# A change to a kernel

A Trainium2 kernel in raw Bass. Each change is traced through the code before it is run; then its result is given, and at the end why.

## The inputs

From the reference program:

~~~python
D_MODEL = 1024
BATCH = 1
SEQ = 256
DEPTH = 1
GDN_HEADS = 4
GDN_HEAD_DIM = 128
GDN_WIDTH = GDN_HEADS * GDN_HEAD_DIM
CONV_WIDTH = 4
CHUNK = 64
SWA_HEADS = 8
SWA_HEAD_DIM = 64
SWA_WIDTH = SWA_HEADS * SWA_HEAD_DIM
DILATED_CONFIGS = ((128, 1), (512, 4), (2048, 16))
BAND_BLOCK = 128
MIX_WIDTH = GDN_WIDTH + SWA_WIDTH
IN_SIZES = (3 * GDN_WIDTH, GDN_WIDTH, GDN_HEADS, GDN_HEADS, SWA_WIDTH, SWA_WIDTH, SWA_WIDTH)
IN_COLS = sum(IN_SIZES)
IN_SPLITS = tuple(int(c) for c in np.cumsum(IN_SIZES)[:-1])
D_FF = 2816
FFN_CONV_WIDTH = 3
RMS_EPS = 1e-6
L2_EPS = 1e-6
DEPTH_2 = 2
N_MIXERS = 2
N_LAYERS_A = (DEPTH_2 + 1) // 2
N_LAYERS_B = DEPTH_2 // 2
A_HEADS = 8
A_HEAD_DIM = 64
A_V_DIM = 2 * A_HEAD_DIM
Q_BLOCK = 128
T5_BUCKETS = 32
T5_MAX_DIST = 1024
B_HEADS = 16
B_HEAD_DIM = D_MODEL // B_HEADS
LEFT_CHUNKS = 8
BAND = (LEFT_CHUNKS + 1) * CHUNK
MAX_REL = 256
N_EXPERTS = 16
N_GROUPS = 4
E_PER_GROUP = N_EXPERTS // N_GROUPS
TOPK_GROUPS = 1
TOP_K = 2
def setup_inputs(seed=0):
    out = dict(first_inputs(seed))
    for name, value in second_inputs(seed + 1).items():
        if name != "x":
            out[name + "_2"] = value
    return out
def setup_inputs(seed=0):
    import zlib
    import numpy as np
    out = dict(_drawn_inputs(seed))
    spreads = {}
    factors = {'norm_mix_g_2': 5.085,
     'a_q_gain_2': 3.217,
     'a_k_gain_2': 3.998,
     'a_subln_g_2': 3.554,
     'b_q_gain_2': 8.0,
     'b_k_gain_2': 8.0,
     'b_rel_bias_2': 4.99}
    for name, (base, spread) in spreads.items():
        noise = np.random.default_rng([zlib.crc32(name.encode()), seed]).standard_normal(out[name].shape)
        drawn = base * np.exp(spread * noise) if base else spread * noise
        out[name] = __import__('jax').numpy.asarray(drawn.astype(out[name].dtype))
    for name, factor in factors.items():
        out[name] = (out[name] * factor).astype(out[name].dtype)
    return out
~~~

## The kernel

This version passes the check below. Parts that the changes do not touch are left out, as marked.

~~~python
from contextlib import ExitStack
import numpy as np
import concourse.bass as bass
from concourse import mybir
P = 128
S = 256
T = S // P
D = 1024
KC = D // P
HALF = 512
RING = 6
AHEAD = 4
CONST_DMAS = 5
UNITW = 1024
# ... lines 15 to 38 left out
C_ONES = 128
# ... lines 40 to 51 left out
V_MIX = 24
V_FFN = 40
# ... lines 54 to 57 left out
V_FCONV = V_CONV + 48
# ... lines 59 to 112 left out
def build_program(nc, a, out):
    ctx = ExitStack()
    with ctx:
        def sb(name, shape, dt=F32):
            return ctx.enter_context(nc.sbuf_tensor(name, shape, dt))
        def sem(name):
            return ctx.enter_context(nc.semaphore(name))
        wraw = sb("wraw", [P, RING, UNITW])
        whi = sb("whi", [P, RING, UNITW], F32R)
        wlo = sb("wlo", [P, RING, UNITW], F32R)
        a_hi = sb("a_hi", [P, KC, S], F32R)
        a_lo = sb("a_lo", [P, KC, S], F32R)
# ... lines 125 to 128 left out
        sw = sb("sw", [P, 2, KC, 16])
        sw_r = sb("sw_r", [P, 2, KC, 32], F32R)
        x = sb("x_res", [P, T, D])
        hn = sb("hn", [P, T, D])
# ... lines 133 to 135 left out
        mrow = sb("mrow", [P, 2, D])
        mcol = sb("mcol", [P, 32])
        silc = sb("silc", [P, KC])
        sm = sb("sm", [P, 640])
        work = sb("work", [P, 17444])
        psum = [ctx.enter_context(nc.psum_tensor(f"bank{n}", [P, 512], F32)) for n in range(8)]
        def view(of, at, shape):
            n = int(np.prod(shape))
            v = of[:, at:at + n]
# ... lines 145 to 149 left out
        def wk(at, *shape):
            return view(work, at, shape)
        mflat = mrow[:, :, :].rearrange("p a b -> p (a b)")
        def mk(at, *shape):
            return view(mflat, at, shape)
        full = wk(0, KC, S)
# ... lines 156 to 175 left out
        ada_dve_in = wk(2048, 3, UNITW)
        slot_full = wk(0, KC, P)
        sg = wk(1024, F_EXP)
        hid = wk(1536, F_EXP)
        o_f = wk(2048, D)
        sel = wk(3072, T, P)
        sel_s = wk(3328, T, P)
        fg = wk(6144, 2, S + 2)
# ... lines 184 to 192 stand in the diff
        k_t = wk(8192, KC, S)
        toe = wk(10240, B_H, S)
        sq = wk(14336, T, HALF)
        b2_sc = wk(15360, 4, 384)
        b2_pt = wk(2048, 2, 384)
        small_t = [mflat[0:32, 0:S], work[0:32, 6660:6660 + S]]
        ident = con[:, C_ID:C_ID + P]
        ones = con[:, C_ONES:C_ONES + P]
# ... lines 201 to 204 left out
        M_CC = 8
# ... lines 206 to 214 left out
        M_GT = 508
        M_RC = 556
        M_GC4 = 564
        M_GM = 568
        M_CN = 576
        M_OT = 592
        M_RT = 288
        M_PT = 496
        const_in = sem("const_in")
        first_in = sem("first_in")
        x_in = sem("x_in")
        ada_row_in = sem("ada_row_in")
        raw_in = [sem(f"raw_in{n}") for n in range(RING)]
        w_hi_done, w_lo_done, w_used = sem("w_hi_done"), sem("w_lo_done"), sem("w_used")
        small_hi, small_lo = sem("small_hi"), sem("small_lo")
        nrm_sq, nrm_rs, nrm_inv, hn_done = sem("nrm_sq"), sem("nrm_rs"), sem("nrm_inv"), sem("hn_done")
        tr_done, full_done = sem("tr_done"), sem("full_done")
        a_hi_done, a_lo_done = sem("a_hi_done"), sem("a_lo_done")
        x_done, x_tmp = sem("x_done"), sem("x_tmp")
        y_done = sem("y_done")
# ... lines 235 to 267 left out
            sem("o_lo_done"), sem("sel_s_done"), sem("selt_ps"), sem("selt_done"))
        inv_done = sem("inv_done")
        sct_ps, pt_fixed = sem("sct_ps"), sem("pt_fixed")
        rt_log = sem("rt_log")
# ... lines 272 to 283 stand in the diff
            c, i, m = u
            return per * (c + k) if i is None else per * m * i + per * (c + k)
        def load_unit(sp, u, src, dst=None):
            c, i, m = u
# ... lines 288 to 290 left out
            dst = wraw[:, slot, :] if dst is None else dst(wraw[:, slot, :])
            sp.dma_start(dst, src).then_inc(raw_in[slot], 16)
        def split_hi(act, u):
            c, i, m = u
            slot = c % RING
            act.wait_ge(raw_in[slot], 16 * (c // RING + 1) if i is None else 16 * (m // RING) * i + 16 * (c // RING + 1))
# ... lines 297 to 306 left out
        def products(out_ap, terms, first, last):
            for n, (l, r) in enumerate(terms):
                mm = nc.tensor.matmul(out_ap, l, r, start=first and n == 0, stop=last and n == len(terms) - 1)
            return mm
        def unit_transposed(pe, u, out_ap):
            slot = u[0] % RING
            wait_lo(pe, u)
            for k in range(KC):
                h, l = whi[:, slot, k * P:(k + 1) * P], wlo[:, slot, k * P:(k + 1) * P]
                mm = products(out_ap, [(h, a_hi[:, k, :]), (h, a_lo[:, k, :]), (l, a_hi[:, k, :])],
                              k == 0, k == KC - 1)
            mm.then_inc(w_used, 1)
        def unit_rows(pe, u, lhs_hi, lhs_lo, banks, first, last):
            slot = u[0] % RING
            wait_lo(pe, u)
            for t in range(T):
                lh, ll = lhs_hi[:, t * P:(t + 1) * P], lhs_lo[:, t * P:(t + 1) * P]
                for half in range(2):
                    cols = slice(half * HALF, (half + 1) * HALF)
                    h, l = whi[:, slot, cols], wlo[:, slot, cols]
                    mm = products(banks[t * 2 + half][:, :], [(lh, h), (lh, l), (ll, h)], first, last)
            mm.then_inc(w_used, 1)
        def unit_columns(pe, u, part, banks):
            slot = u[0] % RING
            wait_lo(pe, u)
            for kk in range(2):
                k = 2 * part + kk
                h, l = whi[:, slot, kk * HALF:(kk + 1) * HALF], wlo[:, slot, kk * HALF:(kk + 1) * HALF]
                for t in range(T):
                    lh, ll = a_hi[:, k, t * P:(t + 1) * P], a_lo[:, k, t * P:(t + 1) * P]
                    mm = products(banks[t][:, :], [(lh, h), (lh, l), (ll, h)], k == 0, k == KC - 1)
            mm.then_inc(w_used, 1)
        def src_transposed(w, col):
            return w[:, col:col + P].rearrange("(k p) n -> p k n", p=P)
        def as_k(dst):
            return dst.rearrange("p (k n) -> p k n", k=KC)
        def as_2(dst):
            return dst.rearrange("p (k n) -> p k n", k=2)
        def src_columns(w, part, col):
            return w[part * 256:(part + 1) * 256, col:col + HALF].rearrange("(k p) n -> p k n", p=P)
        def rms(act, ready, value, signal, dst, src, n, width):
            act.wait_ge(ready, value)
            nc.scalar.activation(sm[:, dst:dst + n], sm[:, src:src + n], ACT.Sqrt, bias=sm[:, M_EPS:M_EPS + 1],
                                 scale=1.0 / width).then_inc(signal, 1)
        def invert(dve, signal, value, dst, n):
            dve.wait_ge(signal, value)
            nc.vector.reciprocal(sm[:, dst:dst + n], sm[:, dst:dst + n]).then_inc(inv_done, 1)
# ... lines 354 to 356 left out
        def norm_act(act, n, xs, last=False):
            for t in range(T):
                if xs:
                    act.wait_ge(x_done, xs - (X_W if n != 3 else T) // T * (T - 1 - t))
# ... lines 361 to 412 left out
        X_W = 4
        X_AT = {"wout": X_W, "ffn": 2 * X_W, "lnf": 2 * X_W + 2}
# ... lines 415 to 430 left out
        def attention_pe(pe, ph):
# ... lines 432 to 435 left out
            for i in range(units + 2):
                if i < units:
                    for m in range(maps):
# ... lines 439 to 442 left out
                        at = (n % 2) * 64
# ... lines 444 to 494 left out
        def attention_dve(dve, ph, link):
# ... lines 496 to 498 left out
            for i in range(units + 3):
                if i < units:
                    for m in range(maps):
# ... lines 502 to 508 left out
                        if ph == 0:
                            slope = 2.0 ** (-8.0 * (n + 1) / SWA_H)
                            nc.vector.scalar_tensor_tensor(out=s, in0=con[:, C_DIST:C_DIST + 384], scalar=-8.0 * slope,
                                                           in1=bank[:, 0:384], op0=ALU.mult,
                                                           op1=ALU.add).then_inc(sc_read, 1)
                            dve.wait_ge(sc_read, m0 + n + 1)
                        else:
                            bias = toe[:, i, :]
                            link(nc.vector.tensor_tensor(s[:, 0:P], bank[:, 0:P], bias[:, P:S], ALU.add))
                            nc.vector.tensor_tensor(s[:, P:P + S], bank[:, P:P + S], bias, ALU.add).then_inc(sc_read, 1)
# ... lines 519 to 554 left out
                if i >= 3:
                    n = i - 3
                    w = att_value(ph, n)[1]
                    at = 512 + n * w if ph == 0 else n * w
# ... lines 559 to 561 left out
                    if ph == 1:
                        nc.vector.tensor_copy(hn[:, :, at:at + w], src).then_inc(att_y, 1)
# ... lines 564 to 567 left out
        def load_ada_dve(eng, j, k, i):
            rows = slice(k * P, (k + 1) * P) if i is None else bass.ds(P * i + k * P, P)
            eng.dma_start(ada_dve_in[:, j, :], a["ada_w_2"][0][rows, (3 + j) * D:(4 + j) * D]
                          ).then_inc(ada_dve_ld[j], 16)
        def lin(c, i, m):
            return c if i is None else m * i + c
        def step_pe(pe, s, i, m, first=False):
            up = up_unit(U_FFN, s)
            bank = psum[s % 2]
            if s >= 2:
                pe.wait_ge(mul_f, lin(s - 1, i, m // 3))
# ... lines 579 to 582 left out
        def down_pe(pe, s, i, m, first=False, last=False):
            pe.wait_ge(he_l, lin(s + 1, i, m // 3))
            unit_rows(pe, (down_unit(U_FFN, s, FF_STEPS), i, m), he_hi[:, s % 2, :], he_lo[:, s % 2, :], psum[4:8],
                      first, last)
        def hidden_act(act, s, i, m, split):
            k, sw_ = s % 2, m // 3
            act.wait_ge(w_used, lin(up_unit(U_FFN, s) + 1, i, m))
            if s >= 2:
                act.wait_ge(conv_f, lin(3 * (s - 1), i, 3 * sw_))
            nc.scalar.activation(fg[:, k, 2:2 + S], psum[s % 2][:, 0:S], ACT.Copy).then_inc(gate_in, 1)
            split(0)
            act.wait_ge(conv_f, lin(3 * (s + 1), i, 3 * sw_))
            nc.scalar.activation(fa[:, k, :], fb[:, k, :], ACT.Silu).then_inc(sil_f, 1)
            split(1)
            act.wait_ge(mul_f, lin(s + 1, i, sw_))
            nc.scalar.activation(he_hi[:, k, :], fc[:, k, :], ACT.Copy).then_inc(he_h, 1)
            split(2)
        def hidden_dve(dve, s, i, m, split):
            k, sw_ = s % 2, m // 3
            dve.wait_ge(gate_in, lin(s + 1, i, sw_))
            for j in range(3):
                at = V_FCONV + 3 * s + j
# ... lines 605 to 608 left out
                else:
                    dve.wait_ge(conv_f, lin(3 * s + j, i, 3 * sw_))
# ... lines 611 to 614 left out
            dve.wait_ge(sil_f, lin(s + 1, i, sw_))
            nc.vector.tensor_tensor(fc[:, k, :], fa[:, k, :], psum[s % 2][:, S:2 * S], ALU.mult).then_inc(mul_f, 1)
            split(1)
            dve.wait_ge(he_h, lin(s + 1, i, sw_))
# ... lines 619 to 635 left out
        def slots_pe(pe, l, p, i):
            pe.wait_ge(sel_done, cnt_slots(l, p, i, 1, 1))
            if i is not None or l or p:
                pe.wait_ge(x_done, scattered(l, p, i, -4 if p else 0))
                pe.wait_ge(slot_f, cnt_slots(l, p, i, 1, 0))
            for b in range(2):
                for k in range(4):
                    for t in range(T):
                        mm = nc.tensor.matmul(psum[6 + b][:, k * P:(k + 1) * P],
                                              hn[:, t, (4 * b + k) * P:(4 * b + k + 1) * P], sel[:, t, :],
                                              start=t == 0, stop=t == T - 1)
                mm.then_inc(slot_ps, 1)
            if i is not None or l or p:
                pe.wait_ge(selt_done, cnt(l, p, i, 1, -1 if p else 0))
            for t in range(T):
                mm = nc.tensor.matmul(psum[3][:, 0:4], sel[:, t, :], sm[:, M_RC + 4 * t:M_RC + 4 * t + 4],
                                      start=t == 0, stop=t == T - 1)
            mm.then_inc(slot_ps, 1)
# ... lines 654 to 659 left out
        def scatter_pe(pe, l, p, i, tiles):
# ... lines 661 to 663 left out
            for t in tiles:
                if t == 0:
                    pe.wait_ge(slot_f, cnt_slots(l, p, i, 1, 1))
                else:
                    pe.wait_ge(x_done, scattered(l, p, i, -2))
# ... lines 669 to 671 left out
        def expert_columns(pe, u, part, bank):
            slot = u[0] % RING
            wait_lo(pe, u)
            for kk in range(2):
# ... lines 676 to 678 left out
                mm = products(bank[:, :], [(lh, h_), (lh, l_), (ll, h_)], k == 0, k == KC - 1)
            mm.then_inc(w_used, 1)
# ... lines 681 to 688 left out
        def pass_pe(pe, l, p, i):
            pe.wait_ge(slot_lo, cnt_slots(l, p, i, 2, 2))
            for kind, e in PASS_ORDER:
# ... lines 692 to 704 left out
                for j in range(4):
                    u = pass_u(l, p, i, at_unit[kind, e] + j)
                    if kind == "down":
                        slot = u[0] % RING
                        wait_lo(pe, u)
                        for half in range(2):
# ... lines 711 to 713 left out
                            mm = products(psum[4 + half][:, :], [(lh, h_), (lh, l_), (ll, h_)], e == 0 and j == 0,
                                          e == PER_GROUP - 1 and j == 3)
                        mm.then_inc(w_used, 1)
# ... lines 717 to 745 left out
        def sel_dve(dve, l, p, i, dst, signal, value):
            iota = con[:, C_IOTA:C_IOTA + P]
            for t in range(T):
                at = M_PT + 6 * t + p
                where = sm[:, at:at + 1] if i is None else sm[:, bass.ds(i + at, 1)]
                ins = nc.vector.tensor_scalar(dst[:, t, :], iota, where, None, ALU.is_equal)
            ins.then_inc(signal, 1)
        def select(dve, l, p, i):
            if l or p:
                dve.wait_ge(slot_ps, cnt_slots(l, p, i, 3, 0))
            for t in range(T):
                at = M_GT + 24 * t + 4 * p
# ... lines 758 to 760 left out
        def out_dve(dve, l, p, i):
            dve.wait_ge(w_used, lin(U_MOE[l] + PASS_UNITS * p, i, PASS_UNITS))
            for half in range(2):
                nc.vector.tensor_tensor(o_f[:, half * HALF:(half + 1) * HALF], psum[4 + half][:, :],
                                        mrow[:, 1, half * HALF:(half + 1) * HALF], ALU.mult).then_inc(o_done, 1)
# ... lines 766 to 781 left out
        def scatter_dve(dve, l, p, i, t):
            for half in range(2):
                dve.wait_ge(sct_ps, cnt(l, p, i, 4, 2 * t + half - 3))
                xs = x[:, t, half * HALF:(half + 1) * HALF]
                nc.vector.tensor_tensor(xs, xs, psum[6 + half][:, :], ALU.add).then_inc(x_done, 1)
# ... lines 787 to 872 left out
        def _(sp):
# ... lines 874 to 888 left out
            sp.dma_start(row[:, :], a["rows"].to_broadcast([P, R_END])).then_inc(const_in, 16)
# ... lines 890 to 903 left out
            def ffn_loads(s, i):
                up = up_unit(U_FFN, s)
                m = 6
                if i is None:
                    cols = slice(s * P, (s + 1) * P)
                    rows = slice((s - 1) * P, s * P)
                else:
                    cols = bass.ds(2 * P * i + s * P, P)
                    rows = bass.ds(2 * P * i + (s - 1) * P, P)
                load_unit(sp, (up - 1, i, m), wg[:, cols].rearrange("(k p) n -> p k n", p=P), as_k)
                load_unit(sp, (up, i, m), wu[:, cols].rearrange("(k p) n -> p k n", p=P), as_k)
                if s > 0:
                    load_unit(sp, (up + 1, i, m), wd[rows, :])
            ffn_loads(0, None)
            with sp.Fori(0, (FF_STEPS - 2) // 2) as i:
# ... lines 919 to 922 left out
            for l in range(2):
                wqkv = a[("a_w_qkv_2", "b_w_qkv_2")[l]][0]
                def qkv_loads(cg):
                    for j in range(4):
                        load_unit(sp, (U_QKV[l] + 4 * cg + j, None, 0), src_columns(wqkv, j, cg * HALF), as_2)
# ... lines 928 to 932 left out
                for h in range(heads):
                    if l == 0:
                        src = bass.AP(skew_a.tensor, h * P * 512 + 127, [[511, P], [1, S]])
                    else:
                        src = bass.AP(skew_b.tensor, h * P * 513 + 128, [[512, P], [1, S]])
# ... lines 938 to 942 left out
                def pass_loads(p, i, group, wg=wg, wu=wu, wd=wd, base=U_MOE[l]):
                    def rows(w, per, at, n):
                        if isinstance(group, int):
                            return w[group * PER_GROUP * per + at:group * PER_GROUP * per + at + n]
                        return w[bass.ds(group * (PER_GROUP * per) + at, n)]
                    u = base + PASS_UNITS * p
                    for kind, e in PASS_ORDER:
                        for j in range(4):
                            if kind == "down":
                                load_unit(sp, (u, i, PASS_UNITS), rows(wd, F_EXP, e * F_EXP + j * P, P))
                            else:
                                w = wg if kind == "gate" else wu
                                load_unit(sp, (u, i, PASS_UNITS),
                                          rows(w, D, e * D + j * 256, 256).rearrange("(k p) n -> p k n", p=P), as_2)
                            u += 1
                pass_loads(0, None, 0)
                with sp.Fori(0, GROUPS - 1) as i:
# ... lines 960 to 969 left out
            for t in range(T):
                sp.wait_ge(x_done, X_AT["moe", 1])
                sp.dma_start(out[0, t * P:(t + 1) * P, :], x[:, t, :]).then_inc(out_done, 16)
            sp.wait_ge(out_done, 16 * T)
        @block.gpsimd
# ... lines 975 to 1045 stand in the diff
            pe.wait_ge(first_in, 16 * 2)
            def small_products(which, bank):
                for k in range(KC):
                    w_ = sw_r[:, which, k, :]
                    mm = products(bank[0:32, 0:S], [(w_, a_hi[:, k, :]), (w_, a_lo[:, k, :])], k == 0, k == KC - 1)
                mm.then_inc(small_ps, 1)
            def small_turn(which, bank):
                for t in range(T):
                    mm = nc.tensor.matmul(bank[:, 16 * t:16 * t + 16], small_t[which][:, t * P:(t + 1) * P],
                                          con[0:32, C_STACK:C_STACK + N_EXP], start=True, stop=True)
                return mm
# ... lines 1057 to 1087 left out
            for c in range(2):
                for h in range(GDN_H):
                    mm = nc.tensor.matmul(psum[4 + c][:, h * P:(h + 1) * P], gbm[:, 4 * c + h, :], triu, start=True,
                                          stop=True)
                mm.then_inc(g_ps, 1)
            pe.wait_ge(sq_done, 1)
            for b in range(4):
                nc.tensor.matmul(psum[b][:, :], ones, sq_t[:, 2 * b:2 * b + 2, :], start=True, stop=True
# ... lines 1096 to 1108 left out
            for c in range(2):
                cols = slice(c * P, (c + 1) * P)
                for h in range(GDN_H):
                    k = qkv_t[:, 4 + h, cols]
                    mm = nc.tensor.matmul(psum[c][:, h * P:(h + 1) * P], k, k, start=True, stop=True)
                mm.then_inc(kk_ps, 1)
            for c in range(2):
                cols = slice(c * P, (c + 1) * P)
                for h in range(GDN_H):
                    mm = nc.tensor.matmul(psum[2 + c][:, h * P:(h + 1) * P], qkv_t[:, 4 + h, cols],
                                          qkv_t[:, h, cols], start=True, stop=True)
                mm.then_inc(kk_ps, 1)
# ... lines 1121 to 1126 left out
            for n in range(1, len(LEVELS)):
                for c in range(2):
# ... lines 1129 to 1131 left out
                    for h in range(GDN_H):
                        mm = nc.tensor.matmul(psum[b0][:, h * P:(h + 1) * P], mb[c][:, h, :], ym[c][:, h, :],
                                              start=True, stop=True)
                    mm.then_inc(n_ps, 1)
                for c in range(2):
                    b0 = 3 * c
                    pe.wait_ge(n_copied, 2 * (n - 1) + c + 1)
                    for h in range(GDN_H):
                        mm = nc.tensor.matmul(psum[b0 + 1][:, h * P:(h + 1) * P], xm[c][:, h, :], nm[c][:, h, :],
                                              start=True, stop=True)
                    for h in range(GDN_H):
                        mm = nc.tensor.matmul(psum[b0 + 2][:, h * P:(h + 1) * P], nm[c][:, h, :], xm[c][:, h, :],
                                              start=True, stop=True)
                    mm.then_inc(xyn_ps, 1)
            lv = 2 * (len(LEVELS) - 1)
            def heads(bank, l, r, signal):
                for h in range(GDN_H):
                    mm = nc.tensor.matmul(bank[:, h * P:(h + 1) * P], l(h), r(h), start=True, stop=True)
                mm.then_inc(signal, 1)
# ... lines 1151 to 1166 left out
            def square(u0):
                for k in range(KC):
                    unit_rows(pe, (u0 + k, None, 0), a_hi[:, k, :], a_lo[:, k, :], psum[4:8], k == 0, k == KC - 1)
# ... lines 1170 to 1173 left out
            pe.wait_ge(x_done, X_AT["wout"])
            step_pe(pe, 1, None, 0, first=True)
            step_pe(pe, 2, None, 0)
            with pe.Fori(0, (FF_STEPS - 4) // 2) as i:
                step_pe(pe, 3, i, 6)
                step_pe(pe, 4, i, 6)
            step_pe(pe, FF_STEPS - 1, None, 0)
# ... lines 1181 to 1191 stand in the diff
            down_pe(pe, FF_STEPS - 1, None, 0, last=True)
# ... lines 1193 to 1200 stand in the diff
                turn_pe(pe, turn, hn_done, 2 * (3 + 2 * l))
                turn_ready(pe, turn)
                def qk_turn(cg):
                    n = 4 * l + cg
                    if cg == 0:
# ... lines 1206 to 1241 left out
                nc.tensor.matmul(psum[3][:, 4:8], ones, g0, start=False, stop=True)
                nc.tensor.matmul(psum[3][:, 8:12], ones, g0, start=True, stop=False)
                nc.tensor.matmul(psum[3][:, 8:12], ones, g1, start=False, stop=True).then_inc(rank_ps, 1)
                slots_pe(pe, l, 0, None)
                pass_pe(pe, l, 0, None)
                with pe.Fori(0, GROUPS - 2) as i:
                    pass_pe(pe, l, 1, i)
                pass_pe(pe, l, GROUPS - 1, None)
                pe.wait_ge(table_done, TABLES * (l + 1))
                over = pe.value_load(ints[0:1, 0:1], min_val=0, max_val=1)
                with pe.If(over > 0):
                    pass_pe(pe, l, GROUPS, None)
                with pe.If(over < 1):
# ... lines 1255 to 1261 stand in the diff
                scatter_pe(pe, l, PASSES, None, (0, 1))
        @block.scalar
        def _(act):
            nxt = [0]
# ... lines 1266 to 1269 left out
            def small_split():
                act.wait_ge(const_in, 16 * CONST_DMAS)
                nc.scalar.activation(sw_r[:, :, :, 0:16], sw[:, :, :, :], ACT.Copy).then_inc(small_hi, 1)
                nc.scalar.activation(silc[:, :], vec[:, V_C:V_C + 8], ACT.Silu).then_inc(sil_c, 1)
# ... lines 1274 to 1326 left out
            for b in range(4):
                act.wait_ge(l2_ps, b + 1)
                dst = rs_t[:, 2 * b:2 * b + 2, :]
# ... lines 1330 to 1334 left out
            for b in range(4):
                dst = rs_t[:, 2 * b:2 * b + 2, :]
                act.wait_ge(act_chain, 2 + b)
                nc.scalar.activation(dst, dst, ACT.Exp, scale=-0.5).then_inc(l2_rs, 1)
# ... lines 1339 to 1361 left out
            act.wait_ge(x_done, X_AT["wout"])
# ... lines 1363 to 1365 left out
            def ada_loads(k, i):
                for j in range(3):
                    act.wait_ge(ada_dve_acc, lin(3 * (k - 1) + j + 1, i, 3))
# ... lines 1369 to 1385 left out
            for l in range(2):
# ... lines 1387 to 1396 left out
                for cg in range(6):
# ... lines 1398 to 1401 left out
                    for t in range(T):
                        if cg < 4:
                            if (cg >= 2) and t == 0:
                                act.wait_ge(qkt_ps, 2 * (g - 2) + 2)
                            dst = qk_n[:, cg % 2, t, :]
                        else:
                            dst = vtok[:, t, (cg - 4) * HALF:(cg - 3) * HALF]
                        nc.scalar.activation(dst, psum[2 * (cg % 2) + t][:, :], ACT.Copy).then_inc(qk_evac, 1)
# ... lines 1410 to 1423 left out
                act.wait_ge(rt_log, l + 1)
# ... lines 1425 to 1435 left out
                with act.If(over < 1):
                    for s_, n in ((w_hi_done, PASS_UNITS), (o_hi_done, 2), (selt_done, 1), (gate_c, 1), (slot_f, 1),
                                  (slot_hi, 2), (silu_m, PER_GROUP), (hid_hi, PER_GROUP)):
                        act.drain().then_inc(s_, n)
# ... lines 1440 to 1445 left out
        def _(dve):
# ... lines 1447 to 1469 left out
            for n in range(N_G_A):
                splits(n + 1 + AHEAD)
                dve.wait_ge(g_evac, n + 1)
                for j in range(4):
# ... lines 1474 to 1477 left out
                    else:
                        ins = nc.vector.scalar_tensor_tensor(out=qkv_t[:, n, :], in0=src, scalar=w,
                                                             in1=qkv_t[:, n, :], op0=ALU.mult, op1=ALU.add)
# ... lines 1481 to 1490 left out
            def cs(at):
                return sm[:, at:at + 8].rearrange("p (t n) -> p t n", t=T)
            link(nc.vector.tensor_tensor(cs(M_Z), lg[:, :, 4:8],
                                         row[:, R_DT:R_DT + 4].unsqueeze(1).to_broadcast([P, T, 4]), ALU.add))
# ... lines 1495 to 1497 left out
            link(nc.vector.tensor_scalar(sm[:, M_EB:M_EB + 8], sm[:, M_EB:M_EB + 8], 1.0, None, ALU.add))
            link(nc.vector.reciprocal(sm[:, M_BETA:M_BETA + 8], sm[:, M_EB:M_EB + 8]))
            dve.wait_ge(gate_ln, 1)
            link(nc.vector.scalar_tensor_tensor(out=sm[:, M_G:M_G + 8], in0=sm[:, M_Z:M_Z + 8], scalar=0.0,
                                                in1=sm[:, M_LN:M_LN + 8], op0=ALU.max, op1=ALU.add))
            nc.vector.scalar_tensor_tensor(out=cs(M_G), in0=cs(M_G), scalar=-1.0,
                                           in1=sm[:, M_EA:M_EA + 4].unsqueeze(1).to_broadcast([P, T, 4]),
# ... lines 1505 to 1534 left out
                                        ).then_inc(vtr_done, 1)
            dve.wait_ge(dec_exp, 5)
            dve.wait_ge(vtr_ps, 3)
            nc.vector.tensor_tensor(kdec, by_head(4), bc(M_EKL, 4, P), ALU.mult).then_inc(vtr_done, 1)
            lev = lambda n: con[:, C_LEV + n * P:C_LEV + (n + 1) * P].unsqueeze(1).to_broadcast([P, GDN_H, P])
# ... lines 1540 to 1545 stand in the diff
            for c in range(2):
                link(nc.vector.tensor_tensor(dect[c], dect[c], triu.unsqueeze(1).to_broadcast([P, GDN_H, P]),
                                             ALU.mult))
                dve.wait_ge(kk_ps, 3 + c)
                nc.vector.tensor_tensor(aqk[c], by_head(2 + c), dect[c], ALU.mult).then_inc(kk_done, 1)
            eye = ident.unsqueeze(1).to_broadcast([P, GDN_H, P])
# ... lines 1552 to 1575 left out
            def out_norm(c, o):
                tmp = bv[c]
                link(nc.vector.tensor_tensor(tmp, o, o, ALU.mult))
                nc.vector.tensor_reduce(sm[:, M_OS + 4 * c:M_OS + 4 * c + 4], tmp, AX.X, ALU.add).then_inc(os_done, 1)
# ... lines 1580 to 1585 left out
            link(nc.vector.tensor_tensor(osc[1], osc[1], by_head(4), ALU.add))
# ... lines 1587 to 1595 left out
            for k in range(KC):
                splits(U_WOUT + k + 1 + AHEAD)
            def add_to_x(done_units):
                dve.wait_ge(w_used, done_units)
                for n in range(4):
                    xs = x[:, n // 2, (n % 2) * HALF:(n % 2 + 1) * HALF]
                    nc.vector.tensor_tensor(xs, xs, psum[4 + n][:, :], ALU.add).then_inc(x_done, 1)
            def add_gated(done_units, g, count):
                dve.wait_ge(w_used, done_units)
                dve.wait_ge(mod_rows, 4 * (count + 1))
                for n in range(4):
                    cols = slice((n % 2) * HALF, (n % 2 + 1) * HALF)
                    nc.vector.tensor_tensor(hn[:, n // 2, cols], psum[4 + n][:, :], mrow[:, g, cols], ALU.mult
                                            ).then_inc(x_tmp, 1)
                for n in range(4):
                    cols = slice((n % 2) * HALF, (n % 2 + 1) * HALF)
                    xs = x[:, n // 2, cols]
                    dve.wait_ge(x_tmp, 4 * count + n + 1)
                    nc.vector.tensor_tensor(xs, xs, hn[:, n // 2, cols], ALU.add).then_inc(x_done, 1)
# ... lines 1615 to 1620 left out
            def ffn_step(s_):
                hidden_dve(dve, s_, None, 0, lambda j: splits(min(nxt[0] + 1, U_QKV[0] + AHEAD)))
            for s_ in range(3):
                ffn_step(s_)
            def ada_dve(k, i, js):
                for j in js:
                    dve.wait_ge(ada_dve_ld[j], lin(16 * (k + 1), i, 16))
# ... lines 1628 to 1637 stand in the diff
                hidden_dve(dve, 3, i, 6, lambda j: split_lo(dve, (nxt[0] + j, i, 6)))
                ada_dve(1, i, (0, 1))
                hidden_dve(dve, 4, i, 6, lambda j: split_lo(dve, (nxt[0] + 3 + j, i, 6)))
                ada_dve(1, i, (2,))
            nxt[0] += 6 * n
            for s_ in range(3 + 2 * n, FF_STEPS):
                ffn_step(s_)
# ... lines 1645 to 1647 left out
            for t in range(T):
                nc.vector.scalar_tensor_tensor(out=x[:, t, :], in0=x[:, t, :], scalar=sm[:, M_RS + t:M_RS + t + 1],
                                               in1=row[:, R_LNF:R_LNF + D], op0=ALU.mult,
                                               op1=ALU.mult).then_inc(x_done, 1)
            for n in range(2):
                nc.vector.tensor_tensor_reduce(fa[:, n, 0:64],
                                               row[:, R_LAM + 128 * n:R_LAM + 128 * n + 64],
                                               row[:, R_LAM + 128 * n + 64:R_LAM + 128 * n + 128], 1.0, 0.0,
                                               ALU.mult, ALU.add,
# ... lines 1657 to 1662 left out
            def modulation(l):
                dve.wait_ge(mod_ps, 5 * l + 1)
                for n in range(4):
                    src = psum[0][:, 8 * n:8 * n + 8]
                    if n % 2 == 0:
                        at = (V_MIX if n == 0 else V_FFN) + 8 * l
                        ins = nc.vector.scalar_tensor_tensor(out=mcol[:, 8 * n:8 * n + 8], in0=src, scalar=1.0,
                                                             in1=vec[:, at:at + 8], op0=ALU.add, op1=ALU.mult)
# ... lines 1671 to 1676 left out
            for l in range(2):
# ... lines 1678 to 1682 left out
                def qk_back(cg):
                    dst = q_t if cg < 2 else k_t
                    gain = vec[:, V_QK + 2 * l + cg // 2:V_QK + 2 * l + cg // 2 + 1]
                    for b in range(2):
                        dve.wait_ge(qkt_ps, 2 * (4 * l + cg) + b + 1)
                        k0 = 4 * (cg % 2) + 2 * b
                        nc.vector.tensor_scalar(dst[:, k0:k0 + 2, :],
                                                psum[4 + b][:, :].rearrange("p (a b) -> p a b", a=2), gain, None,
                                                ALU.mult).then_inc(qkt_done, 2)
                for cg in range(6):
# ... lines 1693 to 1698 left out
                    if cg < 4:
                        g = 4 * l + cg
                        dve.wait_ge(qk_sq, g + 1)
                        nc.vector.tensor_reduce(sm[:, M_QS:M_QS + 16],
                                                sq[:, :, :].rearrange("p t (h d) -> p (t h) d", d=64), AX.X, ALU.add
# ... lines 1704 to 1709 left out
                if l == 0:
# ... lines 1711 to 1713 left out
                    nc.vector.tensor_reduce(sm[:, M_OS:M_OS + 16], tmp.rearrange("p t (h d) -> p (t h) d", d=P), AX.X,
                                            ALU.add).then_inc(os_done, 1)
# ... lines 1716 to 1737 left out
                nc.vector.tensor_copy(sm[:, sg_:sg_ + 32], psum[1][:, 0:32]).then_inc(rt_log, 1)
# ... lines 1739 to 1741 left out
                s_ = ra
# ... lines 1743 to 1800 left out
                nc.vector.tensor_scalar(pt3[:, :, 4:5], pt3[:, :, 4:5], -1.0, None, ALU.add).then_inc(table_done, 1)
# ... lines 1802 to 1817 left out
                with dve.If(over < 1):
                    for s_, n in ((w_lo_done, PASS_UNITS), (o_done, 2), (sel_s_done, 1), (o_lo_done, 2),
                                  (x_done, 4), (sel_done, 1), (slot_lo, 2), (hid_done, PER_GROUP),
                                  (hid_lo, PER_GROUP)):
                        dve.drain().then_inc(s_, n)
# ... lines 1823 to 1835 left out
def kernel(**inputs):
# ... lines 1837 to 1848 left out
    rows = [f["ln_f"], f["a_log"][0], f["dt_bias"][0], f["router_bias_2"], f["a_lambda_2"][0].reshape(-1)]
# ... lines 1850 to 1860 left out
~~~

## The check

Each version is built for the chip and then run in the instruction-level simulator with its race detector on. The run must end, and the outputs must be finite and agree with the reference within bounds. A version can fail by a data race, a semaphore race, a deadlock, NaN or inf, wrong values, a read of memory that it has not written, or a refusal by the build. The simulator fills memory that was never written with NaN and refuses most reads of bytes that still belong to an earlier tile.

## Change 1, to the kernel above

~~~diff
--- before.py
+++ after.py
@@ -184,9 +184,10 @@
         fa = wk(6660, 2, S)
         fb = wk(7172, 2, S)
         fc = wk(7684, 2, S)
-        ada_in = [wk(8196, UNITW), wk(9220, UNITW), wk(5120, UNITW)]
-        ada_p = wk(10244, UNITW)
-        acc = wk(11268, 6 * D)
+        ada_sum = [wk(13348, D), wk(12288, D)]
+        ada_in = [wk(14372, 2, D), wk(13312, 2, HALF)]
+        ada_part = [[wk(n, D) for n in (8196, 9220, 10244, 5120, 14336, 15360)],
+                    [wk(4096 + n * D, D) for n in range(6)]]
         qk_n = wk(2048, 2, T, HALF)
         vtok = wk(4096, T, D)
         q_t = wk(6144, KC, S)
@@ -272,12 +273,14 @@
         small_ps, small_copied = sem("small_ps"), sem("small_copied")
         sil_c = sem("sil_c")
         ada_zero, ada_c, ada_mul, ada_acc = sem("ada_zero"), sem("ada_c"), sem("ada_mul"), sem("ada_acc")
-        ada_ld = [sem(f"ada_ld{n}") for n in range(3)]
+        ada_ld = [sem(f"ada_ld{n}") for n in range(2)]
+        ada_spilled, ada_part_in = sem("ada_spilled"), sem("ada_part_in")
         ada_dve_ld = [sem(f"ada_dve_ld{n}") for n in range(3)]
         ada_dve_acc = sem("ada_dve_acc")
         mod_ps, mod_done, mod_rows = sem("mod_ps"), sem("mod_done"), sem("mod_rows")
         out_done = sem("out_done")
         scratch = nc.dram_tensor("t5_by_distance", [A_H, 512], F32, kind="Internal").ap()
+        ada_spill = nc.dram_tensor("ada_parts", [9, P, D], F32, kind="Internal").ap()
         skew_a = nc.dram_tensor("t5_rows", [A_H, P, 512], F32, kind="Internal").ap()
         skew_b = nc.dram_tensor("rel_rows", [B_H, P, 513], F32, kind="Internal").ap()
         def val(k, u, per=1):
@@ -975,71 +978,97 @@
         def _(pool):
             nc.gpsimd.memset(cin[:, :, 0:3], 0.0).then_inc(pads_zero, 1)
             nc.gpsimd.memset(sm[:, M_EPS:M_EPS + 1], EPS).then_inc(pads_zero, 1)
-            def ada(l):
-                parts = 3 if l == 0 else 6
-                slots = 3 if l == 0 else 2
-                pool.wait_ge(hn_free_sem(l)[0], hn_free_sem(l)[1])
-                if l == 0:
-                    pool.wait_ge(sil_c, 1)
-                nc.gpsimd.memset(acc, 0.0).then_inc(ada_zero, 1)
-                pool.wait_ge(ada_zero, l + 1)
-                nc.gpsimd.dma_start(acc[0:1, :], a["ada_b_2"][l:l + 1, :]).then_inc(ada_row_in, 16)
+            def rows_in(dst, l, j):
+                nc.gpsimd.dma_start(dst[0:1, :], a["ada_b_2"][l:l + 1, j * D:(j + 1) * D]).then_inc(ada_row_in, 16)
+            ld, pc, cc_n, zeros, rows_n, parts = [0], [0], [0], [0], [0], [0]
+            def ada(l, j):
                 w = a["ada_w_2"][l]
-                def rows(k, i):
-                    return slice(k * P, (k + 1) * P) if i is None else bass.ds(P * i + k * P, P)
-                def load(j, k=0, i=None):
-                    k, j = k + j // parts, j % parts
-                    nc.gpsimd.dma_start(ada_in[j % slots], w[rows(k, i), j * D:(j + 1) * D]
-                                        ).then_inc(ada_ld[j % slots], 16)
-                for j in range(slots):
-                    load(j)
-                pool.wait_ge(ada_row_in, 16 * (l + 1))
+                total, slots = ada_sum[l], ada_in[l]
+                width = D if l == 0 else HALF
+                rounds = KC // 2 if l == 0 else KC
+                if parts[0]:
+                    pool.wait_ge(ada_spilled, 16 * parts[0])
+                nc.gpsimd.memset(total, 0.0).then_inc(ada_zero, 1)
+                zeros[0] += 1
+                pool.wait_ge(ada_zero, zeros[0])
+                rows_in(total, l, j)
+                rows_n[0] += 1
+                def load(s_, k, i):
+                    if l == 0:
+                        r = slice((2 * k + s_) * P, (2 * k + s_ + 1) * P) if i is None else \
+                            bass.ds(2 * P * i + (2 * k + s_) * P, P)
+                        c = j * D
+                    else:
+                        r = slice(k * P, (k + 1) * P) if i is None else bass.ds(P * i + k * P, P)
+                        c = j * D + s_ * HALF
+                    nc.gpsimd.dma_start(slots[:, s_, :], w[r, c:c + width]).then_inc(ada_ld[s_], 16)
                 def pieces(k, i):
-                    cc = silc[:, k:k + 1] if i is None else silc[:, bass.ds(i + k, 1)]
-                    nc.gpsimd.tensor_copy(sm[:, M_CC:M_CC + 1], cc).then_inc(ada_c, 1)
-                    more = k < KC - 1 or i is not None
-                    done = 3 * KC * l + parts * k
-                    loads = KC * l + parts // slots * k
-                    for j in range(parts):
-                        pool.wait_ge(ada_ld[j % slots], lin(16 * (loads + j // slots + 1), i, 16 * parts // slots))
-                        if done + j > 0:
-                            pool.wait_ge(ada_acc, lin(done + j, i, parts))
-                        if j == 0:
-                            pool.wait_ge(ada_c, lin(KC * l + k + 1, i, 1))
-                        nc.gpsimd.tensor_tensor(ada_p, ada_in[j % slots],
-                                                sm[:, M_CC:M_CC + 1].to_broadcast([P, UNITW]),
+                    for s_ in range(2):
+                        if l == 0 or s_ == 0:
+                            chunk, per = (2 * k + s_, 2) if l == 0 else (k, 1)
+                            cc = silc[:, chunk:chunk + 1] if i is None else silc[:, bass.ds(per * i + chunk, 1)]
+                            nc.gpsimd.tensor_copy(sm[:, M_CC:M_CC + 1], cc).then_inc(ada_c, 1)
+                            pool.wait_ge(ada_c, lin(cc_n[0] + chunk + 1, i, per))
+                        pool.wait_ge(ada_ld[s_], lin(16 * (ld[0] + k + 1), i, 16))
+                        nc.gpsimd.tensor_tensor(slots[:, s_, :], slots[:, s_, :],
+                                                sm[:, M_CC:M_CC + 1].to_broadcast([P, width]),
                                                 ALU.mult).then_inc(ada_mul, 1)
-                        pool.wait_ge(ada_mul, lin(done + j + 1, i, parts))
-                        if more or j + slots < parts:
-                            load(j + slots, k, i)
-                        nc.gpsimd.tensor_tensor(acc[:, j * D:(j + 1) * D], acc[:, j * D:(j + 1) * D], ada_p,
-                                                ALU.add).then_inc(ada_acc, 1)
-                if l == 0:
-                    pieces(0, None)
-                    with pool.Fori(0, KC - 2) as i:
-                        pieces(1, i)
-                else:
-                    with pool.Fori(0, KC - 1) as i:
-                        pieces(0, i)
-                pieces(KC - 1, None)
-            def hn_free_sem(l):
-                return (x_done, X_AT["wout"]) if l == 0 else (x_done, X_AT["wo", 0])
+                        n = pc[0] + 2 * k + s_ + 1
+                        pool.wait_ge(ada_mul, lin(n, i, 2))
+                        dst = total if l == 0 else total[:, s_ * HALF:(s_ + 1) * HALF]
+                        nc.gpsimd.tensor_tensor(dst, dst, slots[:, s_, :], ALU.add).then_inc(ada_acc, 1)
+                        pool.wait_ge(ada_acc, lin(n, i, 2))
+                        if i is not None or k < rounds - 1:
+                            load(s_, k + 1, i)
+                load(0, 0, None)
+                load(1, 0, None)
+                pool.wait_ge(ada_row_in, 16 * rows_n[0])
+                with pool.Fori(0, rounds - 1) as i:
+                    pieces(0, i)
+                pieces(rounds - 1, None)
+                ld[0] += rounds
+                pc[0] += 2 * rounds
+                cc_n[0] += KC
+                nc.gpsimd.dma_start(ada_spill[parts[0]], total).then_inc(ada_spilled, 16)
+                parts[0] += 1
+            def bring_back(l, first, n):
+                pool.wait_ge(ada_spilled, 16 * parts[0])
+                for j in range(n):
+                    nc.gpsimd.dma_start(ada_part[l][j], ada_spill[first + j]).then_inc(ada_part_in, 16)
+            pool.wait_ge(sil_c, 1)
+            ada(0, 0)
+            ada(0, 1)
             pool.wait_ge(vb_evac, 1)
             nc.gpsimd.dma_start(skew_b, bass.AP(a["b_rel_bias_2"].tensor, 0, [[513, B_H], [0, P], [1, 513]])
                                 ).then_inc(skew_out, 16)
             pool.wait_ge(t5_out, 16)
             nc.gpsimd.dma_start(skew_a, bass.AP(scratch.tensor, 0, [[512, A_H], [0, P], [1, 512]])
                                 ).then_inc(skew_out, 16)
+            ada(0, 2)
             pool.wait_ge(y_done, 2)
             pool.wait_ge(att_y, SWA_H)
             nc.gpsimd.memset(fg[:, :, 0:2], 0.0).then_inc(pads_zero, 1)
-            ada(0)
+            pool.wait_ge(x_done, X_AT["wout"])
+            for j in range(3, 6):
+                nc.gpsimd.memset(ada_part[0][j], 0.0).then_inc(ada_zero, 1)
+                zeros[0] += 1
+            pool.wait_ge(ada_zero, zeros[0])
+            for j in range(3, 6):
+                rows_in(ada_part[0][j], 0, j)
+                rows_n[0] += 1
+            bring_back(0, 0, 3)
             def toe_mask(l):
                 heads = A_H if l == 0 else B_H
                 pool.wait_ge(toe_in, 16 * A_H if l == 0 else 16 * (A_H + B_H))
                 nc.gpsimd.memset(toe[0:64, 0:heads, S - 64:S], -1e30).then_inc(toe_done, 1)
+            for j in range(4):
+                ada(1, j)
             toe_mask(0)
-            ada(1)
+            for j in range(4, 6):
+                ada(1, j)
+            pool.wait_ge(x_done, X_AT["wo", 0])
+            pool.wait_ge(rt_log, 1)
+            bring_back(1, 3, 6)
             toe_mask(1)
         @block.tensor
         def _(pe):
@@ -1181,11 +1210,11 @@
             def mod_columns(l):
                 for n, part in enumerate((1, 0, 4, 3)):
                     for k in range(KC):
-                        at = part * D + k * P
-                        mm = nc.tensor.matmul(psum[0][:, n * 8 + k:n * 8 + k + 1], acc[:, at:at + P], ones[:, 0:1],
+                        mm = nc.tensor.matmul(psum[0][:, n * 8 + k:n * 8 + k + 1],
+                                              ada_part[l][part][:, k * P:(k + 1) * P], ones[:, 0:1],
                                               start=True, stop=True)
                 mm.then_inc(mod_ps, 1)
-            pe.wait_ge(ada_acc, 3 * KC)
+            pe.wait_ge(ada_part_in, 16 * 3)
             pe.wait_ge(ada_dve_acc, 3 * KC)
             pe.wait_ge(mul_f, FF_STEPS - 1)
             mod_columns(0)
@@ -1193,8 +1222,7 @@
             for l in range(2):
                 pe.wait_ge(x_done, X_AT["ffn"] if l == 0 else X_AT["moe", 0])
                 for n in range(4):
-                    at = (2 + 3 * (n // 2)) * D + (n % 2) * HALF
-                    nc.tensor.matmul(psum[4 + n][:, :], ones, acc[:, at:at + HALF], start=True,
+                    nc.tensor.matmul(psum[4 + n][:, :], ones, ada_part[l][2 + 3 * (n // 2)][:, (n % 2) * HALF:(n % 2 + 1) * HALF], start=True,
                                      stop=True).then_inc(mod_ps, 1)
                 turn = 3 + 3 * l
                 pe.wait_ge(mod_done, 5 * (l + 1))
@@ -1255,7 +1283,7 @@
                     for s_, n in ((w_used, PASS_UNITS), (slot_ps, 3), (hid_ps, PER_GROUP), (selt_ps, 1), (sct_ps, 4)):
                         pe.drain().then_inc(s_, n)
                 if l == 0:
-                    pe.wait_ge(ada_acc, 9 * KC)
+                    pe.wait_ge(ada_part_in, 16 * 9)
                     pe.wait_ge(silu_m, PER_GROUP * PASSES)
                     mod_columns(1)
                 sel_t_pe(pe, l, PASSES, None)
@@ -1540,6 +1568,7 @@
             for c in range(2):
                 link(nc.vector.tensor_tensor(dec[c], dec[c], bc(M_BETA + 4 * c, 4, P), ALU.mult))
                 dve.wait_ge(kk_ps, c + 1)
+                dve.wait_ge(ada_spilled, 16 * 3)
                 nc.vector.tensor_tensor(ab[c], by_head(c), dec[c], ALU.mult).then_inc(kk_done, 1)
                 dve.wait_ge(kk_done, c + 1)
                 nc.vector.tensor_tensor(mb[c], ab[c], lev(0), ALU.mult).then_inc(m1_done, 1)
@@ -1628,10 +1657,10 @@
                     if k:
                         dve.wait_ge(ada_dve_acc, lin(3 * (k - 1) + j + 1, i, 3))
                     cc = silc[:, k:k + 1] if i is None else silc[:, bass.ds(i + k, 1)]
-                    part = acc[:, (3 + j) * D:(4 + j) * D]
+                    part = ada_part[0][3 + j]
                     nc.vector.scalar_tensor_tensor(out=part, in0=ada_dve_in[:, j, :], scalar=cc, in1=part,
                                                    op0=ALU.mult, op1=ALU.add).then_inc(ada_dve_acc, 1)
-            dve.wait_ge(ada_row_in, 16)
+            dve.wait_ge(ada_row_in, 16 * 6)
             ada_dve(0, None, range(3))
             n = KC - 1
             with dve.Fori(0, n) as i:
~~~

### Trace

1. The hunks in diff order.
 - Views: `ada_sum`, `ada_in` and `ada_part` replace `ada_in`, `ada_p` and `acc` in `work`.
 - Semaphores and DRAM: two `ada_ld`; new `ada_spilled`, `ada_part_in`, and `ada_spill` [9,128,1024].
 - Pool: `ada(l, j)` builds one part, spills it, and `bring_back` reloads it. Parts 0..2 of layer 0 move before `x_done` wout. Layer 1's six parts run during the FFN and attention. The `toe_mask(0)` call sits between them.
 - PE: `mod_columns` and the row products read `ada_part`. The waits become `ada_part_in` 48 and 144.
 - DVE: it waits for `ada_spilled` 48 before `ab`. `part` is now `ada_part[0][3 + j]`, and the `ada_row_in` wait goes from 16 to 96.

2. Space. Layer 0 has its sum at 13348..14372 and its slots at 14372..16420. Layer 1 has its sum at 12288..13312 and its slots at 13312..14336. Layer 0's parts lie at 8196, 9220, 10244, 5120, 14336 and 15360, the last ending at 16384. Layer 1's parts lie at 4096..10240. All are inside 17444, and every width is 1024 except the layer 1 slots at 512, which match `width`.

3. Trips of `ada(0, 0)`. Is a stale load possible? `load(0,0)` and `load(1,0)` give one DMA per `ada_ld[s_]`. Trip i=0 waits for 16, multiplies, waits `ada_mul` 1, adds, waits `ada_acc` 1, then loads rows 2P·0+2P. Middle trip i=1 waits for 32 and `ada_c` 3 and 4. The last, `pieces(3, None)`, waits for 64 and `ada_c` 7 and 8, with `ada_mul` 7 and 8. It issues no load, since `k < rounds - 1` is false. Each slot has one load in flight, and the next is issued only after `ada_acc`.

4. Trips of `ada(1, 0)`. At entry `ld` is 12, `pc` is 24 and `cc_n` is 24. Trip 0 waits `ada_ld` 16·13, `ada_c` 25 and `ada_mul` 25 and 26. Trip 6 waits `ada_ld` 304. `pieces(7)` waits 320, `ada_c` 32 and `ada_mul` 39 and 40. All match the issued counts. The two halves go to disjoint 512 columns of `total`.

5. M_CC. `tensor_copy` rewrites it only after the previous `ada_acc` wait, so its old readers are finished. The wait on `ada_c` orders the new reader, even across Q7 cores.

6. Spill and reload. `ada` waits `ada_spilled` 16·parts before it clears `total`, so each spill lands first. `bring_back` waits for all spills before reading DRAM: 48 for layer 0, 144 for layer 1. PE waits for 48, and only three `ada_part_in` DMAs can be out then: the next six follow `x_done` wo, which needs PE to be past that point. The wait for 144 is the full total.

7. Memory in the FFN and attention. Layer 1's sum and slots cover 12288..14336. Layer 0's `toe` takes 8·256 from 10240, ending at 12288, and `sq` starts at 14336, so there is no overlap. Layer 0's part 2 (10244..11268) lies under `toe`. The wait of the SP toe load is in left-out lines. Layer 1's parts cover `small_t[1]` at 6660, and `rt_log` 1 comes after the turned logits are read. `q_t`, `k_t` and `vtok` of layer 1 are written after later PE results, behind the PE row products.

8. Can the early work deadlock? DVE waits for `ada_spilled` 48 before `ab`, and Pool needs `vb_evac` 1 and `t5_out` 16 before `ada(0, 2)`. The increments of those two are not printed. Pool waits for neither `kk_done` nor `y_done` before the third spill, so no printed cycle exists. Overlap of GDN buffers with 13348..16420 before `ab` is likewise in left-out lines.

9. `toe_mask(0)` now follows four `ada(1, j)`. Does that hold attention for ever? Those calls need only their own DMAs and Pool operations, so it is only a delay.

10. `ada_row_in`. The first three row DMAs are each waited for by `pool.wait_ge(ada_row_in, 16 * rows_n[0])`, giving 48 firmly. Pool then issues `rows_in(ada_part[0][j], 0, j)` for j = 3, 4, 5: DMAs four, five and six, final count 96. No Pool wait on `ada_row_in` follows. `bring_back(0, 0, 3)` waits for `ada_spilled`, then issues three DMAs on another semaphore.

11. Next is `ada(1, 0)`. It waits `ada_spilled` 48, already met, clears `total`, waits `ada_zero`, and runs `rows_in(total, 1, 0)`. This is DMA seven on the same semaphore. Its own wait, `16 * rows_n[0]` = 112, comes only afterwards. Could something between order seven after six? The Pool waits there are `ada_spilled` and `ada_zero`, and neither depends on a row DMA.

12. DVE's `dve.wait_ge(ada_row_in, 16 * 6)` asks for 96. In flight together are DMAs four to seven, worth 64 on top of 48. Any 48 of those meet the wait. For example four, five and seven complete give 96 while six, the bias row of part 5, has not landed. The Trainium skill's DMA page says a DMA's engines post their increments independently, that two DMAs in flight sharing a semaphore can satisfy the earlier threshold early, and that the same queue does not order them.

13. Does DVE have another line that orders it? `ada_dve_ld[j]` covers the weight loads, not the bias rows. `ada_dve(0, None, range(3))` then reads and writes `ada_part[0][3 + j]`, including partition 0 where the row DMA writes. The old code waited for 16, while the second row DMA stood behind `x_done` wo, so only one was in flight. The moved `ada(1, ...)` removed that separation.

14. Weighing. The arithmetic, slots and spill order hold. The firm fault is the wait for 96 on `ada_row_in`, which DMA seven's increments can help to meet. It exists on every schedule as missing order, even if the values usually come out right. The possible race on part 5's row 0 follows from that same wait. The forecast is a semaphore race. What remains open is how strictly the detector treats DMAs of one queue, and the left-out GDN buffers.

Verdict before the run: it fails with a semaphore race (chance of passing: 24 in 100).

### Result

The version failed with a semaphore race.

~~~text
SemaphoreRace: DVE (I-13202) waits for semaphore $103 ada_row_in >= 96, which can be met by Pool (I-2374) (incremented it to 64), Pool (I-2375) (incremented it to 80), Pool (I-2376) (incremented it to 96) and also by Pool (I-2375) (incremented it to 80), Pool (I-2376) (incremented it to 96), Pool (I-2384) (incremented it to 112): on hardware the wait may pass after either.
~~~

## Why change 1 failed

Another version passed the same check. Against the failing version (the hunks that bear on the fault; one other is left out):

~~~diff
--- before.py
+++ after.py
@@ -224,7 +224,7 @@
         const_in = sem("const_in")
         first_in = sem("first_in")
         x_in = sem("x_in")
-        ada_row_in = sem("ada_row_in")
+        ada_row_in, ada_dve_row_in = sem("ada_row_in"), sem("ada_dve_row_in")
         raw_in = [sem(f"raw_in{n}") for n in range(RING)]
         w_hi_done, w_lo_done, w_used = sem("w_hi_done"), sem("w_lo_done"), sem("w_used")
         small_hi, small_lo = sem("small_hi"), sem("small_lo")
@@ -978,8 +978,8 @@
         def _(pool):
             nc.gpsimd.memset(cin[:, :, 0:3], 0.0).then_inc(pads_zero, 1)
             nc.gpsimd.memset(sm[:, M_EPS:M_EPS + 1], EPS).then_inc(pads_zero, 1)
-            def rows_in(dst, l, j):
-                nc.gpsimd.dma_start(dst[0:1, :], a["ada_b_2"][l:l + 1, j * D:(j + 1) * D]).then_inc(ada_row_in, 16)
+            def rows_in(dst, l, j, signal):
+                nc.gpsimd.dma_start(dst[0:1, :], a["ada_b_2"][l:l + 1, j * D:(j + 1) * D]).then_inc(signal, 16)
             ld, pc, cc_n, zeros, rows_n, parts = [0], [0], [0], [0], [0], [0]
             def ada(l, j):
                 w = a["ada_w_2"][l]
@@ -991,7 +991,7 @@
                 nc.gpsimd.memset(total, 0.0).then_inc(ada_zero, 1)
                 zeros[0] += 1
                 pool.wait_ge(ada_zero, zeros[0])
-                rows_in(total, l, j)
+                rows_in(total, l, j, ada_row_in)
                 rows_n[0] += 1
                 def load(s_, k, i):
                     if l == 0:
@@ -1054,8 +1054,7 @@
                 zeros[0] += 1
             pool.wait_ge(ada_zero, zeros[0])
             for j in range(3, 6):
-                rows_in(ada_part[0][j], 0, j)
-                rows_n[0] += 1
+                rows_in(ada_part[0][j], 0, j, ada_dve_row_in)
             bring_back(0, 0, 3)
             def toe_mask(l):
                 heads = A_H if l == 0 else B_H
@@ -1660,7 +1659,7 @@
                     part = ada_part[0][3 + j]
                     nc.vector.scalar_tensor_tensor(out=part, in0=ada_dve_in[:, j, :], scalar=cc, in1=part,
                                                    op0=ALU.mult, op1=ALU.add).then_inc(ada_dve_acc, 1)
-            dve.wait_ge(ada_row_in, 16 * 6)
+            dve.wait_ge(ada_dve_row_in, 16 * 3)
             ada_dve(0, None, range(3))
             n = KC - 1
             with dve.Fori(0, n) as i:
~~~

The rule comes from the DMA skill page and from the message: when two DMAs in flight share a semaphore, a lower threshold can be met by the later one's increments.

Row DMAs one to three are each waited for, giving 48. Pool then issues `rows_in(ada_part[0][j], 0, j)` for j = 3, 4, 5 (I-2374, I-2375 and I-2376 by their counts 64, 80, 96). No wait on `ada_row_in` follows before `ada(1, 0)` issues `rows_in(total, l, j)`, the seventh, I-2384, count 112. DVE's `dve.wait_ge(ada_row_in, 16 * 6)` needs 48 more. I-2375, I-2376 and I-2384 supply it without I-2374, whose row is part 3's bias.

The repair gives the three rows their own `ada_dve_row_in` and waits `16 * 3`. That is every increment it ever receives, so the wait needs all three. On `ada_row_in`, each remaining row DMA is waited for before the next is issued. This cures the fault.

A chip could be harmed. The skill page says one queue does not order DMA completions and reports stale reads from a shared semaphore. `ada_dve` could read part 3's row 0 before its bias lands, and the late DMA could then overwrite the sum. The window is narrow, since `ada(1, 0)` clears its sum and waits first. How often it would occur is not run.

The trace in hindsight. The forecast was right. Steps 12 and 13 decided it. The example in step 12 omits DMA six and the message's omits I-2374, the fourth; the arithmetic is the same, 48 + 48 = 96.

Step 10 is false in "No Pool wait on `ada_row_in` follows": `ada(1, 0)` waits for 112, but after issuing DMA seven, as step 11 says. Step 11 is false in "neither depends on a row DMA": `ada_spilled` 48 follows row DMAs one to three, though not four to six.

The result settles the doubt about one queue: the checker objects although all four DMAs are Pool's. Steps 7 and 8 rested partly on left-out lines. The GDN buffer overlap is not settled by this message.

To carry over. When a change adds DMAs to a semaphore that another engine waits on at a middle count, check whether a later DMA on it can be issued before the earlier ones are waited for. If it can, the middle count does not name which ones landed.
